# A change to a kernel

A Trainium2 kernel in raw Bass. Each change is traced through the code before it is run; then its result is given, and at the end why.

## The inputs

From the reference program:

~~~python
D_MODEL = 1024
BATCH = 1
SEQ = 256
DEPTH = 2
RET_HEADS = 4
RET_DK = 128
RET_DV = 128
GDN_HEADS = 4
GDN_DK = 128
GDN_DV = 128
CONV_K = 4
CHUNK = 64
ROPE_BASE = 10000.0
N_BRANCH = 2
BRANCH_W = 512
D_FF = 2816
N_EXPERTS = 8
TOP_K = 2
MOE_BLOCK = 256
EPS = 1e-6
N_DENSE = (DEPTH + 1) // 2
N_MOE = DEPTH // 2
RET_QK_W = RET_HEADS * RET_DK
RET_V_W = RET_HEADS * RET_DV
GDN_QK_W = GDN_HEADS * GDN_DK
GDN_V_W = GDN_HEADS * GDN_DV
CONV_CH = 2 * GDN_QK_W + GDN_V_W
IN_SPLITS = (RET_QK_W, RET_QK_W, RET_V_W, RET_V_W, CONV_CH, GDN_V_W, GDN_HEADS, GDN_HEADS, D_MODEL, D_MODEL)
IN_COLS = sum(IN_SPLITS)
kernel_name = 'hybrid_retention_gdn_moe_block'
_drawn_inputs = setup_inputs
def setup_inputs(seed: int = 0) -> dict:
    key = jax.random.key(seed)
    ks = jax.random.split(key, 20)
    f32 = jnp.float32
    def nrm(k, shape, fan_in):
        return jax.random.normal(k, shape, f32) * (fan_in ** -0.5)
    def gain(k, shape):
        return 1.0 + 0.02 * jax.random.normal(k, shape, f32)
    x = jax.random.normal(ks[0], (BATCH, SEQ, D_MODEL), f32)
    norm_mix = gain(ks[1], (DEPTH, D_MODEL))
    w_in = nrm(ks[2], (DEPTH, D_MODEL, IN_COLS), D_MODEL)
    conv_w = nrm(ks[3], (DEPTH, CONV_K, CONV_CH), CONV_K)
    a_log = jnp.log(jax.random.uniform(ks[4], (DEPTH, GDN_HEADS), f32, minval=1.0, maxval=16.0))
    dt = jnp.exp(jax.random.uniform(ks[5], (DEPTH, GDN_HEADS), f32, minval=math.log(1e-3), maxval=math.log(1e-1)))
    dt_bias = dt + jnp.log(-jnp.expm1(-dt))
    gdn_norm = gain(ks[6], (DEPTH, GDN_DV))
    w_branch = nrm(ks[7], (DEPTH, N_BRANCH, BRANCH_W, D_MODEL), BRANCH_W)
    w_out = nrm(ks[8], (DEPTH, D_MODEL, D_MODEL), D_MODEL)
    norm_ffn = gain(ks[9], (DEPTH, D_MODEL))
    dense_w_gate = nrm(ks[10], (N_DENSE, D_MODEL, D_FF), D_MODEL)
    dense_w_up = nrm(ks[11], (N_DENSE, D_MODEL, D_FF), D_MODEL)
    dense_w_down = nrm(ks[12], (N_DENSE, D_FF, D_MODEL), D_FF)
    router = nrm(ks[13], (N_MOE, D_MODEL, N_EXPERTS), D_MODEL)
    moe_w_gate = nrm(ks[14], (N_MOE, N_EXPERTS, D_MODEL, D_FF), D_MODEL)
    moe_w_up = nrm(ks[15], (N_MOE, N_EXPERTS, D_MODEL, D_FF), D_MODEL)
    moe_w_down = nrm(ks[16], (N_MOE, N_EXPERTS, D_FF, D_MODEL), D_FF)
    final_norm = gain(ks[17], (D_MODEL,))
    return {'x': x, 'norm_mix': norm_mix, 'w_in': w_in, 'conv_w': conv_w, 'a_log': a_log, 'dt_bias': dt_bias,
            'gdn_norm': gdn_norm, 'w_branch': w_branch, 'w_out': w_out, 'norm_ffn': norm_ffn,
            'dense_w_gate': dense_w_gate, 'dense_w_up': dense_w_up, 'dense_w_down': dense_w_down,
            'router': router, 'moe_w_gate': moe_w_gate, 'moe_w_up': moe_w_up, 'moe_w_down': moe_w_down,
            'final_norm': final_norm}
def setup_inputs(seed=0):
    import zlib
    import numpy as np
    out = dict(_drawn_inputs(seed))
    spreads = {}
    factors = {}
    for name, (base, spread) in spreads.items():
        noise = np.random.default_rng([zlib.crc32(name.encode()), seed]).standard_normal(out[name].shape)
        drawn = base * np.exp(spread * noise) if base else spread * noise
        out[name] = __import__('jax').numpy.asarray(drawn.astype(out[name].dtype))
    for name, factor in factors.items():
        out[name] = (out[name] * factor).astype(out[name].dtype)
    return out
~~~

## The kernel

This version passes the check below. Parts that the changes do not touch are left out, as marked.

~~~python
import math
from contextlib import ExitStack
import numpy as np
import concourse.bass as bass
from concourse import mybir
DM = 1024
SEQ = 256
DEPTH = 2
H = 4
DH = 128
CONV_K = 4
DFF = 2816
NEXP = 8
EPS = 1e-6
IN_COLS = 6152
P = 128
NT = SEQ // P
KD = DM // P
TH = NT * H
COL_RQ, COL_RK, COL_RV, COL_RG, COL_CONV, COL_GZ, COL_AB, COL_GATE = 0, 512, 1024, 1536, 2048, 3584, 4096, 4104
UNIT = 2048
SLOTS = 11
FF_CHUNK = 256
NCHUNK = DFF // FF_CHUNK
PASS_UNITS = 3 * NCHUNK
assert PASS_UNITS % SLOTS == 0
CONV_GROUPS = 3
FILL_GROUPS = [COL_RQ, COL_RK, COL_RV, COL_RG, COL_GZ]
GATE_GROUPS = 4
MIX_UNITS = 2 * (CONV_GROUPS + len(FILL_GROUPS) + GATE_GROUPS) + 4 + 4
LAYER0_UNITS = MIX_UNITS + PASS_UNITS
STATIC_UNITS = LAYER0_UNITS + MIX_UNITS
LEVELS = [1, 2, 4, 8, 16, 32, 64]
C_ID, C_ONE, C_TRI, C_MASK = 0, 128, 256, 384
C_ROT = C_MASK + 128 * len(LEVELS)
C_DEC = C_ROT + NT * 256
C_LOW = C_DEC + H * 256
# ... lines 38 to 44 stand in the diff
    i = np.arange(P)[None, :]
    c[:, C_ID:C_ID + P] = (i == j)
    c[:, C_ONE:C_ONE + P] = 1.0
    c[:, C_TRI:C_TRI + P] = (j <= i)
# ... lines 49 to 67 left out
    c[:, C_LOW:C_LOW + NEXP * NEXP] = (e[None, :] < e[:, None]).reshape(1, -1)
    c[:, C_IOTA:C_IOTA + P] = i
    return c
def build(nc, x, norm_mix, w_in, conv_w, a_log, dt_bias, gdn_norm, w_branch, w_out, norm_ffn,
# ... lines 72 to 77 stand in the diff
    ctx = ExitStack()
    with ctx:
        def sb(name, *shape):
            return ctx.enter_context(nc.sbuf_tensor(name, [P, *shape], f32))
        def sem(name):
            return ctx.enter_context(nc.semaphore(name))
# ... lines 84 to 89 stand in the diff
        par = sb("par", P)
        wab = sb("wab", DEPTH, KD, 8)
        wrt = sb("wrt", KD, NEXP)
# ... lines 93 to 98 stand in the diff
        work = sb("work", 4, TH * P)
        attnT = sb("attnT", TH, P)
        prod = qkvT[:, 8:12, :].rearrange("p a b -> p (a b)").rearrange("p (a b) -> p a b", b=P)
        umask = sb("umask", TH, P)
        rT = sb("rT", 2, H, SEQ)
        rv = sb("rv", NT, H * DH)
        rgs = sb("rgs", NT, H * DH)
        gzs = sb("gzs", NT, H * DH)
        st0 = umask[:, :, :].rearrange("p a b -> p (a b)").rearrange("p (h n) -> p h n", h=H)
# ... lines 108 to 133 stand in the diff
        at = [0]
        def small(n):
            at[0] += n
# ... lines 137 to 140 left out
        gx, nx, e1, den, s1, s2, poly, sp = (small(TH) for _ in range(8))
# ... lines 142 to 147 left out
        rqsq = small(TH)
        logit, rank, sel = small(NT * NEXP), small(NT * NEXP), small(NT * NEXP)
        gw = small(NT * NEXP)
# ... lines 151 to 158 stand in the diff
        ps = [ctx.enter_context(nc.psum_tensor(f"ps{n}", [P, 512], f32)) for n in range(8)]
        def quad(ap, n=4):
            return ap.rearrange("p (a b) -> p a b", a=n)
        def over(ap, n):
            return ap.unsqueeze(2).to_broadcast([P, ap.shape[1], n])
# ... lines 164 to 179 left out
        S = {name: sem("s_" + name) for name in PER_LAYER}
        N_CONST = 11
        s_const = sem("s_const")
        s_fnorm = sem("s_fnorm")
        s_zero = sem("s_zero")
        s_par_ps = sem("s_par_ps")
        s_par = sem("s_par")
        s_ea = sem("s_ea")
        unit_used = sem("unit_used")
        loaded = [sem(f"loaded{n}") for n in range(SLOTS)]
        dve_chain = sem("dve_chain")
        pool_chain = sem("pool_chain")
        ffn_th = sem("ffn_th")
        ffn_a1 = sem("ffn_a1")
        ffn_act = sem("ffn_act")
        ffn_drained = sem("ffn_drained")
        gcur_ready = sem("gcur_ready")
        pcur_ready = sem("pcur_ready")
# ... lines 198 to 210 stand in the diff
        router_ps = sem("router_ps")
        router_e = sem("router_e")
        router_in = sem("router_in")
        s_fin_ss = sem("s_fin_ss")
        s_fin_rs = sem("s_fin_rs")
        s_final = sem("s_final")
        s_out = sem("s_out")
        def upto(layer, name, k):
            assert 0 <= k < PER_LAYER[name], (name, k)
            return layer * PER_LAYER[name] + k + 1
        def unit(i):
            return ring[:, i % SLOTS, :]
# ... lines 223 to 242 left out
        def pass_order():
            o = []
            for c in range(NCHUNK):
                o += [("gate", c), ("up", c)]
# ... lines 247 to 252 stand in the diff
                return wd(cols).rearrange("(j p) n -> p j n", p=P)
            return (wg if kind == "gate" else wu)(cols).rearrange("(k p) n -> p k n", p=P)
        block = ctx.enter_context(nc.Block())
        @block.sync
        def _(sp):
            for dst, src in [
# ... lines 259 to 266 left out
                    (alog[:, :], a_log.rearrange("(o l) n -> o (l n)", o=1).to_broadcast([P, DEPTH * H])),
                    (dtb[:, :], dt_bias.rearrange("(o l) n -> o (l n)", o=1).to_broadcast([P, DEPTH * H])),
                    (gnorm[:, :, :].rearrange("p l n -> p (l n)"),
# ... lines 270 to 277 stand in the diff
            for layer in range(DEPTH):
                for src in mixer_units(layer):
                    load(i, src)
# ... lines 281 to 287 left out
            def expert_round(rnd):
                with sp.Fori(0, NEXP) as e:
                    for j, (kind, c) in enumerate(pass_order()):
# ... lines 291 to 299 stand in the diff
                expert_round(1)
            for t in range(NT):
                sp.wait_ge(s_final, t + 1)
                sp.dma_start(out[0, t * P:(t + 1) * P, :], hs[:, t, :]).then_inc(s_out, 16)
            sp.wait_ge(s_out, 16 * NT)
        @block.tensor
        def _(pe):
            mm = nc.tensor.matmul
            used = [0]
            def arrived(i):
                pe.wait_ge(loaded[i % SLOTS], 16 * (i // SLOTS + 1))
            def w(layer, name, k):
                pe.wait_ge(S[name], upto(layer, name, k))
# ... lines 313 to 320 left out
            def proj_block(layer, i, t, bank):
# ... lines 322 to 324 left out
                for k in range(KD):
                    m = mm(ps[bank][:, :], hnT[:, k, t * P:(t + 1) * P], block_of(i + k // 4)[:, k % 4, :],
                           start=(k == 0), stop=(k == KD - 1))
                    if t == 1 and k in (3, 7):
                        m.then_inc(unit_used, 1)
                    elif k == KD - 1:
                        m.then_inc(S["proj_first"], 1)
            def mixer(layer, base):
# ... lines 333 to 528 left out
                for r in range(2):
# ... lines 530 to 532 left out
                    for n in range(2):
# ... lines 534 to 540 left out
                        last.then_inc(unit_used, 1)
# ... lines 542 to 549 left out
                for n in range(4):
# ... lines 551 to 553 left out
                    for k in (2 * n, 2 * n + 1):
                        for t in range(NT):
                            for f in range(2):
                                last = mm(ps[4 + 2 * t + f][:, :], hnT[:, k, t * P:(t + 1) * P],
                                          v[:, k % 2, f * 512:(f + 1) * 512], start=(k == 0), stop=(k == KD - 1))
# ... lines 559 to 586 stand in the diff
                    for t in range(NT):
                        last = mm(ps[6 + k // 4][:, (k % 4) * P:(k % 4 + 1) * P], hs[:, t, k * P:(k + 1) * P],
                                  gsel[:, t, :], start=(t == 0), stop=(t == NT - 1))
                    if k % 4 == 3:
                        last.then_inc(xg_ps, 1)
                for t in range(NT):
                    last = nc.tensor.transpose(ps[1][:, t * P:(t + 1) * P], gsel[:, t, :], ident)
                last.then_inc(gt_ps, 1)
# ... lines 595 to 639 stand in the diff
                        last = mm(ps[4 - 2 * t + f][:, :], gselT[:, t, :], y_sb[:, f * 512:(f + 1) * 512],
# ... lines 641 to 653 stand in the diff
            norm_transposes(0, 1)
            w(0, "hnT_ready", 7)
            dense_pass(MIX_UNITS)
# ... lines 657 to 669 left out
            mm(ps[0][:, 2 * NEXP:3 * NEXP], ones, selm[:, NEXP:2 * NEXP], start=False, stop=True).then_inc(pos_ps, 1)
# ... lines 671 to 675 left out
        def _(act):
            go = nc.scalar.activation
            def w(layer, name, k):
                act.wait_ge(S[name], upto(layer, name, k))
            def scale_rows(layer, n):
                for t in range(NT):
                    w(layer, "rstd", n)
                    go(hs[:, t, :], h[:, t, :], ACT.Copy, scale=rs[:, t:t + 1]).then_inc(S["hs_ready"], 1)
            def mixer(layer, base):
# ... lines 685 to 687 left out
                go(tb, ps[6][:, 0:16].rearrange("p (t n) -> p t n", t=NT)[:, :, 4:8], ACT.Tanh,
                   scale=0.5).then_inc(S["gat_e"], 1)
                for g in range(CONV_GROUPS):
                    act.wait_ge(unit_used, base + 2 * g + 2)
                    for ct in range(4):
                        col = 32 + layer * 48 + 3 * 12 + 4 * g + ct
                        go(qkvT[:, 4 * g + ct, :], ps[2 * g + ct // 2][:, (ct % 2) * SEQ:(ct % 2 + 1) * SEQ],
                           ACT.Copy, scale=par[:, col:col + 1]).then_inc(S["tap0"], 1)
# ... lines 696 to 698 left out
                    go(th[:, :, :].rearrange("p a b -> p (a b)"),
                       qkvT[:, 4 * g:4 * g + 4, :].rearrange("p a b -> p (a b)"), ACT.Tanh,
                       scale=0.5).then_inc(S["th_conv"], 1)
# ... lines 702 to 711 left out
                def filler():
# ... lines 713 to 719 left out
                    else:
                        act.wait_ge(unit_used, base + 2 * CONV_GROUPS + 2 * g + 2)
                    if g == 2:
                        go(rv[:, t, :], ps[t][:, :], ACT.Copy).then_inc(S["rv_done"], 1)
                    else:
                        n = 2 * (g - 3) + t
                        w(layer, "rope_done" if g == 3 else "rg_done", 3 if g == 3 else t)
                        go(th[:, t, :], ps[t][:, :], ACT.Tanh, scale=0.5).then_inc(S["th_g"], 1)
                for lv in range(1, len(LEVELS)):
                    for t in range(NT):
# ... lines 730 to 733 left out
                        go(prod[:, 4 * t:4 * t + 4, :].rearrange("p a b -> p (a b)"), ps[2 + t][:, :],
                           ACT.Copy).then_inc(S["p_ready"], 1)
# ... lines 736 to 738 left out
                go(vnew[:, 0, :], ps[2][:, :], ACT.Copy).then_inc(S["vn_ready"], 1)
                w(layer, "rqT_ps", 0)
                go(rT[:, 0, 0:2, :], quad(ps[0][:, :], 2), ACT.Copy)
                go(rT[:, 0, 2:4, :], quad(ps[1][:, :], 2), ACT.Copy).then_inc(S["rqT_ready"], 1)
                w(layer, "st_ps", 0)
                go(state[:, :, :], quad(ps[3][:, :]), ACT.Copy).then_inc(S["st_ready"], 1)
                w(layer, "rkT_ps", 0)
                go(rT[:, 1, 0:2, :], quad(ps[4][:, :], 2), ACT.Copy)
                go(rT[:, 1, 2:4, :], quad(ps[5][:, :], 2), ACT.Copy).then_inc(S["rkT_ready"], 1)
                w(layer, "vn_ps", 1)
                go(vnew[:, 1, :], ps[4][:, :], ACT.Copy).then_inc(S["vn_ready"], 1)
                w(layer, "go_ps", 1)
                for g in range(GATE_GROUPS):
                    for t in range(NT):
                        if t == 0:
                            w(layer, "proj_first", 5 + g)
                        else:
                            act.wait_ge(unit_used, base + 2 * (CONV_GROUPS + len(FILL_GROUPS) + g) + 2)
                        go(gates[:, t, g * 512:(g + 1) * 512], ps[2 + t][:, :], ACT.Tanh,
                           scale=0.5).then_inc(S["gate_done"], 1)
                for r in range(2):
                    w(layer, "rt_ps", r)
                    go(rT[:, r, 0:2, :], quad(ps[4 + 2 * r][:, :], 2), ACT.Copy)
                    go(rT[:, r, 2:4, :], quad(ps[5 + 2 * r][:, :], 2), ACT.Copy).then_inc(S["rt_ready"], 1)
# ... lines 763 to 805 stand in the diff
            mixer(0, 0)
            scale_rows(0, 1)
# ... lines 808 to 816 stand in the diff
            with act.If(act.value_load(over_i[0:1, 0:1], min_val=0, max_val=1)):
                expert_round(1)
        @block.gpsimd
        def _(pool):
# ... lines 821 to 826 left out
            def w(layer, name, k):
                pool.wait_ge(S[name], upto(layer, name, k))
# ... lines 829 to 832 left out
            def mixer(layer, base):
                rstd(layer, 0)
                w(layer, "g_ready", 0)
                tt(einv, tiled(tri, TH), over(gcol, P), ALU.mult).then_inc(S["trig_ready"], 1)
# ... lines 837 to 844 left out
                tt(umask[:, :, :], tiled(ident, TH), over(cneg, P), ALU.mult).then_inc(S["diagc_ready"], 1)
# ... lines 846 to 871 left out
        def _(dve):
            V = nc.vector
            tt, tsc, stt = V.tensor_tensor, V.tensor_scalar, V.scalar_tensor_tensor
# ... lines 875 to 881 left out
            def w(layer, name, k):
                dve.wait_ge(S[name], upto(layer, name, k))
# ... lines 884 to 888 left out
            def norm(layer, n):
                sumsq(S["sumsq"])
                for m in range(4):
                    w(layer, "hT_ps", 4 * n + m)
                    col = 16 * n + layer * KD + 2 * m
                    sig(tt(hnT[:, 2 * m:2 * m + 2, :], quad(ps[m][:, :], 2), over(par[:, col:col + 2], SEQ),
                           ALU.mult), "hnT_ready")
            def mixer(layer, base):
# ... lines 897 to 923 left out
                for g in range(CONV_GROUPS):
                    for s in range(1, CONV_K):
                        for ct in range(4):
# ... lines 927 to 929 left out
                            col = 32 + layer * 48 + (3 - s) * 12 + n
# ... lines 931 to 995 left out
                def filler():
# ... lines 997 to 1001 left out
                    if g < 2:
# ... lines 1003 to 1009 left out
                        dst = rrot[:, g, t, :]
# ... lines 1011 to 1016 left out
                    else:
                        n = 2 * (g - 3) + t
                        w(layer, "th_g", n)
                        dst, name = (rgs, "rg_done") if g == 3 else (gzs, "gz_half")
# ... lines 1021 to 1076 left out
                dve.wait_ge(unit_used, base + MIX_UNITS - 6)
# ... lines 1078 to 1083 left out
                dve.wait_ge(unit_used, base + MIX_UNITS - 4)
# ... lines 1085 to 1091 left out
                    sig(tt(hs[:, t, :], gates[:, t, 0:DM], gates[:, t, DM:2 * DM], ALU.add), "m_ready")
                dve.wait_ge(unit_used, base + MIX_UNITS)
                for t in range(NT):
                    for f in range(2):
# ... lines 1096 to 1151 stand in the diff
                    for f in range(2):
                        c = slice(f * 512, (f + 1) * 512)
                        last = stt(h[:, t, c], ps[4 - 2 * t + f][:, :], gcur[:, t:t + 1], h[:, t, c],
                                   ALU.mult, ALU.add)
# ... lines 1156 to 1168 stand in the diff
            mixer(0, 0)
            norm(0, 1)
            dense_pass(MIX_UNITS)
# ... lines 1172 to 1186 left out
            tt(p0, tv[:, :, 1], tv[:, :, 0], ALU.subtract).then_inc(router_in, 1)
# ... lines 1188 to 1190 left out
            link(tt(p1, pd, p0, ALU.mult))
            link(tsc(sel, rank, 0.0, None, ALU.is_equal))
            link(tt(quad(gw, NT), quad(sel, NT), over(p0, NEXP), ALU.mult))
# ... lines 1194 to 1199 stand in the diff
            dve.wait_ge(pos_ps, 1)
            pv = quad(posm, NT)[:, :, 0:NEXP]
            link(tt(pv, quad(ps[0][:, 0:NT * NEXP], NT), quad(selm, NT), ALU.mult))
            tsc(posm, posm, -1.0, None, ALU.add).then_inc(moe_drained, 1)
# ... lines 1204 to 1206 left out
            V.tensor_copy(over_i[:, :], over_f).then_inc(over_ready, 1)
# ... lines 1208 to 1214 left out
            for t in range(NT):
                stt(hs[:, t, :], h[:, t, :], rs[:, t:t + 1], fnorm, ALU.mult, ALU.mult).then_inc(s_final, 1)
# ... lines 1217 to 1231 left out
~~~

## The check

Each version is built for the chip and then run in the instruction-level simulator with its race detector on. The run must end, and the outputs must be finite and agree with the reference within bounds. A version can fail by a data race, a semaphore race, a deadlock, NaN or inf, wrong values, a read of memory that it has not written, or a refusal by the build. The simulator fills memory that was never written with NaN and refuses most reads of bytes that still belong to an earlier tile.

## Change 1, to the kernel above

~~~diff
--- before.py
+++ after.py
@@ -38,7 +38,8 @@
 C_IOTA = C_LOW + NEXP * NEXP
 C_COLS = C_IOTA + P
 ROUNDS = 2
-NGATHER = NEXP + 1
+SPLITS = 3
+assert PASS_UNITS % SPLITS == 0
 def shape_constants():
     c = np.zeros((P, C_COLS), np.float32)
     j = np.arange(P)[:, None]
@@ -72,6 +73,7 @@
           dense_w_gate, dense_w_up, dense_w_down, router, moe_w_gate, moe_w_up, moe_w_down,
           final_norm, consts, out):
     f32 = mybir.dt.float32
+    f32r = mybir.dt.float32r
     ALU = mybir.AluOpType
     ACT = mybir.ActivationFunctionType
     AX = mybir.AxisListType
@@ -84,6 +86,7 @@
         ring = sb("ring", SLOTS, UNIT)
         h = sb("h", NT, DM)
         hs = sb("hs", NT, DM)
+        hnT_at = [nc.sbuf_base]
         hnT = sb("hnT", KD, SEQ)
         cst = sb("cst", C_COLS)
         rows = sb("rows", P)
@@ -93,6 +96,9 @@
         alog = sb("alog", DEPTH * H)
         dtb = sb("dtb", DEPTH * H)
         gnorm = sb("gnorm", DEPTH, DH)
+        sm = sb("sm", 640)
+        over_i = ctx.enter_context(nc.sbuf_tensor("over_i", [P, 1], mybir.dt.int32))
+        phase_base = nc.sbuf_base
         qkvT = sb("qkvT", 12, SEQ)
         th = sb("th", 2, 512)
         sq = sb("sq", 2, H, SEQ)
@@ -108,26 +114,44 @@
         st1 = sb("st1", H, P)
         bv = sb("bv", NT, H * DH)
         kdec = sb("kdec", H, DH)
-        sm = sb("sm", 640)
         decay, un, dinv, einv = (work[:, n, :].rearrange("p (a b) -> p a b", b=P) for n in range(4))
         vnew = work[:, 2, :].rearrange("p (t n) -> p t n", t=NT)
-        fnorm = work[:, 0, :]
         gates = work[:, :, :].rearrange("p a n -> p (a n)").rearrange("p (t n) -> p t n", t=NT)
         rrot = hs[:, :, :].rearrange("p a (b n) -> p a b n", b=NT)
         o_ret = sq[:, 0, :, :].rearrange("p a b -> p (a b)").rearrange("p (t n) -> p t n", t=NT)
         o_gdn = sq[:, 1, :, :].rearrange("p a b -> p (a b)").rearrange("p (t n) -> p t n", t=NT)
         state = sb("state", H, DH)
-        over_i = ctx.enter_context(nc.sbuf_tensor("over_i", [P, 1], mybir.dt.int32))
         rhs1 = prod[:, 0:4, :].rearrange("p a b -> p (a b)")
         qs_sb = prod[:, 4:8, :].rearrange("p a b -> p (a b)")
-        a1 = rT[:, :, :, :].rearrange("p a b c -> p (a b c)").rearrange("p (a n) -> p a n", n=512)
-        act_sb = a1[:, 2:4, :].rearrange("p a (j n) -> p a j n", j=2)
-        xgT = attnT
-        gsel = bv[:, 0, 0:NT * P].rearrange("p (t n) -> p t n", t=NT)
-        gselT = bv[:, 1, 0:NT * P].rearrange("p (t n) -> p t n", t=NT)
-        a_tok = rgs[:, 0, :].rearrange("p (b n) -> p b n", b=2)
-        actT = gzs[:, :, 0:2 * P].rearrange("p b (j n) -> p b j n", j=2)
-        y_sb = rv[:, :, :].rearrange("p a n -> p (a n)")
+        place = [phase_base]
+        def phase(name, dt, *shape, at=None):
+            if at is None:
+                at = place[0]
+                place[0] += 4 * int(np.prod(shape))
+            return nc.alloc_sbuf_tensor_at(name, [P, *shape], dt, offset=at)
+        w_hi = phase("w_hi", f32r, SPLITS, UNIT)
+        w_lo = phase("w_lo", f32r, SPLITS, UNIT)
+        th_f = phase("th_f", f32, 2, 2 * FF_CHUNK)
+        a1 = phase("a1", f32, 2, 2 * FF_CHUNK)
+        both = place[0]
+        x_hi = phase("x_hi", f32r, KD, SEQ)
+        x_lo = phase("x_lo", f32r, KD, SEQ)
+        dense_end = place[0]
+        place[0] = both
+        xg_hi = phase("xg_hi", f32r, KD, P)
+        xg_lo = phase("xg_lo", f32r, KD, P)
+        y_sb = phase("y_sb", f32, DM)
+        gsel = phase("gsel", f32, NT, P)
+        gselT = phase("gselT", f32, NT, P)
+        a_tok = phase("a_tok", f32, 2, FF_CHUNK)
+        assert max(dense_end, place[0]) <= nc.sbuf_usable_end
+        hn_at = hnT_at[0]
+        act_hi = phase("act_hi", f32r, 2, 2, SEQ, at=hn_at)
+        act_lo = phase("act_lo", f32r, 2, 2, SEQ, at=hn_at + 4 * 4 * SEQ)
+        actT_hi = phase("actT_hi", f32r, 2, 2, P, at=hn_at)
+        actT_lo = phase("actT_lo", f32r, 2, 2, P, at=hn_at + 4 * 4 * P)
+        fnorm_t = phase("fnorm_t", f32, DM, at=hn_at + 4 * 8 * P)
+        fnorm = fnorm_t[:, :]
         ident = cst[:, C_ID:C_ID + P]
         ones = cst[:, C_ONE:C_ONE + P]
         tri = cst[:, C_TRI:C_TRI + P]
@@ -151,8 +175,8 @@
         top = small(NT * 8)
         pd, p0, p1 = small(NT), small(NT), small(NT)
         gcur = small(NT)
-        posm = sm[:, at[0]:at[0] + NT * NGATHER]
-        at[0] += NT * NGATHER
+        posm = sm[:, at[0]:at[0] + NT * NEXP]
+        at[0] += NT * NEXP
         selm, pcur, cntm, over_f = small(NT * NEXP), small(NT), small(1), small(1)
         cmp1 = prod[:, 0, :].rearrange("p (t n) -> p t n", t=NT)
         cmp2 = prod[:, 1, :].rearrange("p (t n) -> p t n", t=NT)
@@ -198,13 +222,23 @@
         sel_ready = sem("sel_ready")
         pos_ps = sem("pos_ps")
         over_ready = sem("over_ready")
+        hi_ready = sem("hi_ready")
+        lo_ready = sem("lo_ready")
+        x_hi_ready = sem("x_hi_ready")
+        x_lo_ready = sem("x_lo_ready")
+        act_hi_ready = sem("act_hi_ready")
+        act_lo_ready = sem("act_lo_ready")
+        s_gain = sem("s_gain")
+        gained = sem("gained")
         g_built = sem("g_built")
         xg_ps = sem("xg_ps")
         gt_ps = sem("gt_ps")
-        xg_ready = sem("xg_ready")
+        xg_hi_ready = sem("xg_hi_ready")
+        xg_lo_ready = sem("xg_lo_ready")
         gt_ready = sem("gt_ready")
         aT_ps = sem("aT_ps")
-        aT_ready = sem("aT_ready")
+        aT_hi_ready = sem("aT_hi_ready")
+        aT_lo_ready = sem("aT_lo_ready")
         y_ready = sem("y_ready")
         sc_ps = sem("sc_ps")
         moe_drained = sem("moe_drained")
@@ -247,6 +281,8 @@
                 if c:
                     o.append(("down", c - 1))
             return o + [("down", NCHUNK - 1)]
+        def split_of(j):
+            return w_hi[:, j % SPLITS, :], w_lo[:, j % SPLITS, :]
         def pass_unit(wg, wu, wd, kind, c):
             cols = slice(c * FF_CHUNK, (c + 1) * FF_CHUNK)
             if kind == "down":
@@ -270,8 +306,11 @@
                      gdn_norm.rearrange("(o l) n -> o (l n)", o=1).to_broadcast([P, DEPTH * DH]))]:
                 sp.dma_start(dst, src).then_inc(s_const, 16)
             def load(i, src):
-                if i >= SLOTS:
-                    sp.wait_ge(unit_used, i - SLOTS + 1)
+                before = i - SLOTS
+                if MIX_UNITS <= before < LAYER0_UNITS:
+                    sp.wait_ge(lo_ready, before - MIX_UNITS + 1)
+                elif before >= 0:
+                    sp.wait_ge(unit_used, before + 1)
                 shape = unit(i).rearrange("p (k n) -> p k n", k=src.shape[1])
                 sp.dma_start(shape, src).then_inc(loaded[i % SLOTS], 16)
             i = 0
@@ -291,9 +330,10 @@
                         i = STATIC_UNITS + rnd * NEXP * PASS_UNITS + j
                         src = pass_unit(lambda s: moe_w_gate[0, e, :, s], lambda s: moe_w_up[0, e, :, s],
                                         lambda s: moe_w_down[0, e, s, :], kind, c)
-                        sp.wait_ge(unit_used, e * PASS_UNITS + (i - SLOTS + 1))
+                        sp.wait_ge(lo_ready, e * PASS_UNITS + ((1 + rnd * NEXP) * PASS_UNITS + j - SLOTS + 1))
                         shape = unit(i).rearrange("p (k n) -> p k n", k=src.shape[1])
                         sp.dma_start(shape, src).then_inc(loaded[i % SLOTS], 16)
+            sp.wait_ge(unit_used, STATIC_UNITS)
             expert_round(0)
             sp.wait_ge(over_ready, 1)
             with sp.If(sp.value_load(over_i[0:1, 0:1], min_val=0, max_val=1)):
@@ -559,28 +599,36 @@
                     last.then_inc(unit_used, 1)
                     i += 1
                 assert i == base + MIX_UNITS
+            def product(dst, xh, xl, yh, yl, start, stop):
+                mm(dst, xh, yh, start=start, stop=False)
+                mm(dst, xh, yl, start=False, stop=False)
+                return mm(dst, xl, yh, start=False, stop=stop)
             def dense_pass(base):
+                pe.wait_ge(x_lo_ready, 4)
                 for j, (kind, c) in enumerate(pass_order()):
-                    i = base + j
-                    arrived(i)
+                    pe.wait_ge(lo_ready, j + 1)
+                    wh, wl = split_of(j)
                     if kind == "down":
-                        pe.wait_ge(ffn_act, c + 1)
-                        v = unit(i).rearrange("p (j n) -> p j n", j=2)
+                        pe.wait_ge(act_lo_ready, c + 1)
+                        vh, vl = (v.rearrange("p (j n) -> p j n", j=2) for v in (wh, wl))
                         for jj in range(2):
                             for t in range(NT):
+                                tok = slice(t * P, (t + 1) * P)
                                 for f in range(2):
-                                    last = mm(ps[4 + 2 * t + f][:, :], act_sb[:, c % 2, jj, t * P:(t + 1) * P],
-                                              v[:, jj, f * 512:(f + 1) * 512],
-                                              start=(c == 0 and jj == 0), stop=(c == NCHUNK - 1 and jj == 1))
+                                    col = slice(f * 512, (f + 1) * 512)
+                                    last = product(ps[4 + 2 * t + f][:, :], act_hi[:, c % 2, jj, tok],
+                                                   act_lo[:, c % 2, jj, tok], vh[:, jj, col], vl[:, jj, col],
+                                                   c == 0 and jj == 0, c == NCHUNK - 1 and jj == 1)
                     else:
                         n = 2 * (c % 2) + (kind == "up")
                         if c >= 2:
                             pe.wait_ge(ffn_act, c - 1)
-                        v = unit(i).rearrange("p (k n) -> p k n", k=KD)
+                        vh, vl = (v.rearrange("p (k n) -> p k n", k=KD) for v in (wh, wl))
                         for jj in range(2):
+                            ff = slice(jj * P, (jj + 1) * P)
                             for k in range(KD):
-                                last = mm(ps[n][:, jj * SEQ:(jj + 1) * SEQ], v[:, k, jj * P:(jj + 1) * P],
-                                          hnT[:, k, :], start=(k == 0), stop=(k == KD - 1))
+                                last = product(ps[n][:, jj * SEQ:(jj + 1) * SEQ], vh[:, k, ff], vl[:, k, ff],
+                                               x_hi[:, k, :], x_lo[:, k, :], k == 0, k == KD - 1)
                     last.then_inc(unit_used, 1)
             def gather():
                 for k in range(KD):
@@ -595,45 +643,47 @@
             def transpose_act(q, c):
                 pe.wait_ge(ffn_act, q * NCHUNK + NCHUNK + c + 1)
                 if c >= 2:
-                    pe.wait_ge(aT_ready, q * NCHUNK + c - 1)
+                    pe.wait_ge(aT_lo_ready, q * NCHUNK + c - 1)
                 for jj in range(2):
                     last = nc.tensor.transpose(ps[6 + c % 2][:, jj * P:(jj + 1) * P],
                                                a_tok[:, c % 2, jj * P:(jj + 1) * P], ident)
                 last.then_inc(aT_ps, 1)
-            def expert_pass(rnd, e):
+            def expert_pass(rnd, e, final):
                 q = e + rnd * NEXP
-                g = e + rnd * NGATHER
-                pe.wait_ge(xg_ready, 2 * g + 2)
-                pe.wait_ge(gt_ready, g + 1)
+                pe.wait_ge(xg_lo_ready, 2 * q + 2)
+                pe.wait_ge(gt_ready, q + 1)
                 for j, (kind, c) in enumerate(pass_order()):
-                    i = STATIC_UNITS + rnd * NEXP * PASS_UNITS + j
                     if kind == "down" and c == NCHUNK - 1:
                         transpose_act(q, c)
-                    pe.wait_ge(loaded[i % SLOTS], e * (16 * PASS_UNITS // SLOTS) + 16 * (i // SLOTS + 1))
+                    pe.wait_ge(lo_ready, q * PASS_UNITS + PASS_UNITS + j + 1)
+                    wh, wl = split_of(j)
                     if kind == "down":
-                        pe.wait_ge(aT_ready, q * NCHUNK + c + 1)
+                        pe.wait_ge(aT_lo_ready, q * NCHUNK + c + 1)
                         if c == 0:
                             pe.wait_ge(moe_drained, q * 2 + 1)
-                        v = unit(i).rearrange("p (j n) -> p j n", j=2)
+                        vh, vl = (v.rearrange("p (j n) -> p j n", j=2) for v in (wh, wl))
                         for jj in range(2):
                             for f in range(2):
-                                last = mm(ps[4 + f][:, :], actT[:, c % 2, jj, :], v[:, jj, f * 512:(f + 1) * 512],
-                                          start=(c == 0 and jj == 0), stop=(c == NCHUNK - 1 and jj == 1))
+                                col = slice(f * 512, (f + 1) * 512)
+                                last = product(ps[4 + f][:, :], actT_hi[:, c % 2, jj, :], actT_lo[:, c % 2, jj, :],
+                                               vh[:, jj, col], vl[:, jj, col],
+                                               c == 0 and jj == 0, c == NCHUNK - 1 and jj == 1)
                     else:
                         n = 2 * (c % 2) + (kind == "up")
                         if kind == "gate":
                             pe.wait_ge(ffn_act, q * NCHUNK + NCHUNK + c - 1)
                             if c == 1:
                                 pe.wait_ge(moe_drained, q * 2 + 1)
-                        v = unit(i).rearrange("p (k n) -> p k n", k=KD)
+                        vh, vl = (v.rearrange("p (k n) -> p k n", k=KD) for v in (wh, wl))
                         for k in range(KD):
-                            last = mm(ps[n][:, 0:FF_CHUNK], xgT[:, k, :], v[:, k, :],
-                                      start=(k == 0), stop=(k == KD - 1))
+                            last = product(ps[n][:, 0:FF_CHUNK], xg_hi[:, k, :], xg_lo[:, k, :],
+                                           vh[:, k, :], vl[:, k, :], k == 0, k == KD - 1)
                     last.then_inc(unit_used, 1)
                     if kind == "gate" and c:
                         transpose_act(q, c - 1)
-                pe.wait_ge(g_built, g + 2)
-                gather()
+                if not final:
+                    pe.wait_ge(g_built, q + 2)
+                    gather()
                 pe.wait_ge(y_ready, q + 1)
                 for t in range(NT):
                     for f in range(2):
@@ -641,13 +691,12 @@
                                   start=True, stop=True)
                     last.then_inc(sc_ps, 1)
             def expert_round(rnd):
-                pe.wait_ge(g_built, rnd * NGATHER + 1)
-                if rnd:
-                    pe.wait_ge(xg_ready, 2 * NGATHER)
-                    pe.wait_ge(gt_ready, NGATHER)
+                pe.wait_ge(gained, 2)
+                pe.wait_ge(g_built, rnd * NEXP + 1)
                 gather()
-                with pe.Fori(0, NEXP) as e:
-                    expert_pass(rnd, e)
+                with pe.Fori(0, NEXP - 1) as e:
+                    expert_pass(rnd, e, False)
+                expert_pass(rnd, NEXP - 1, True)
             pe.wait_ge(s_const, 16 * N_CONST)
             nc.tensor.transpose(ps[7][:, 0:P], rows[:, :], ident).then_inc(s_par_ps, 1)
             mixer(0, 0)
@@ -763,43 +812,85 @@
                 for m in range(4):
                     w(layer, "mT_ps", m)
                     go(hnT[:, 2 * m:2 * m + 2, :], quad(ps[m][:, :], 2), ACT.Copy).then_inc(S["mT_ready"], 1)
+            def split_high(it, off, j, load_value):
+                act.wait_ge(loaded[(MIX_UNITS + j) % SLOTS], load_value)
+                act.wait_ge(unit_used, off + (j - SPLITS + 1))
+                go(split_of(j)[0], unit(MIX_UNITS + j), ACT.Copy).then_inc(hi_ready, 1)
+            def dense_load_value(j):
+                return 16 * ((MIX_UNITS + j) // SLOTS + 1)
+            def expert_load_value(q, j):
+                return q * (16 * PASS_UNITS // SLOTS) + 16 * ((STATIC_UNITS + j) // SLOTS + 1)
             def dense_pass(base):
-                order = pass_order()
-                for c in range(NCHUNK):
-                    act.wait_ge(unit_used, base + order.index(("gate", c)) + 1)
-                    if c >= 2:
-                        act.wait_ge(ffn_a1, c - 1)
-                    go(th[:, c % 2, :], ps[2 * (c % 2)][:, :], ACT.Tanh, scale=0.5).then_inc(ffn_th, 1)
+                for m in range(4):
+                    w(0, "hnT_ready", 4 + m)
+                    go(x_hi[:, 2 * m:2 * m + 2, :], hnT[:, 2 * m:2 * m + 2, :], ACT.Copy).then_inc(x_hi_ready, 1)
+                for j in range(SPLITS):
+                    split_high(0, base, j, dense_load_value(j))
+                for j, (kind, c) in enumerate(pass_order()):
+                    if kind == "gate":
+                        act.wait_ge(unit_used, base + j + 1)
+                        if c >= 2:
+                            act.wait_ge(ffn_a1, c - 1)
+                        go(th_f[:, c % 2, :], ps[2 * (c % 2)][:, :], ACT.Tanh, scale=0.5).then_inc(ffn_th, 1)
+                    elif kind == "up":
+                        act.wait_ge(ffn_act, c + 1)
+                        if c == 0:
+                            act.wait_ge(x_lo_ready, 4)
+                        if c >= 2:
+                            act.wait_ge(unit_used, base + pass_order().index(("down", c - 2)) + 1)
+                        go(act_hi[:, c % 2, :, :].rearrange("p j n -> p (j n)"), a1[:, c % 2, :],
+                           ACT.Copy).then_inc(act_hi_ready, 1)
+                    if j + SPLITS < PASS_UNITS:
+                        split_high(0, base, j + SPLITS, dense_load_value(j + SPLITS))
             def copy_actT(q, c):
                 act.wait_ge(aT_ps, q * NCHUNK + c + 1)
                 if c >= 2:
                     act.wait_ge(unit_used, q * PASS_UNITS + STATIC_UNITS + pass_order().index(("down", c - 2)) + 1)
-                go(actT[:, c % 2, :, :], quad(ps[6 + c % 2][:, 0:2 * P], 2), ACT.Copy).then_inc(aT_ready, 1)
+                go(actT_hi[:, c % 2, :, :], quad(ps[6 + c % 2][:, 0:2 * P], 2), ACT.Copy).then_inc(aT_hi_ready, 1)
+            def copy_gathered(g):
+                for m in range(2):
+                    act.wait_ge(xg_ps, g * 2 + m + 1)
+                    go(xg_hi[:, 4 * m:4 * m + 4, :], quad(ps[6 + m][:, :]), ACT.Copy).then_inc(xg_hi_ready, 1)
             def copy_gselT(g):
                 act.wait_ge(gt_ps, g + 1)
-                go(gselT, quad(ps[1][:, 0:NT * P], NT), ACT.Copy).then_inc(gt_ready, 1)
-            def expert_pass(rnd, e):
+                go(gselT[:, :, :], quad(ps[1][:, 0:NT * P], NT), ACT.Copy).then_inc(gt_ready, 1)
+            def expert_pass(rnd, e, final):
                 q = e + rnd * NEXP
                 off = q * PASS_UNITS + STATIC_UNITS
-                order = pass_order()
-                for c in range(NCHUNK):
-                    act.wait_ge(unit_used, off + order.index(("gate", c)) + 1)
-                    act.wait_ge(ffn_a1, q * NCHUNK + NCHUNK + c - 1)
-                    go(th[:, c % 2, 0:FF_CHUNK], ps[2 * (c % 2)][:, 0:FF_CHUNK], ACT.Tanh,
-                       scale=0.5).then_inc(ffn_th, 1)
-                    if c:
-                        copy_actT(q, c - 1)
-                copy_actT(q, NCHUNK - 1)
-                act.wait_ge(unit_used, off + PASS_UNITS)
-                for f in range(2):
-                    last = go(y_sb[:, f * 512:(f + 1) * 512], ps[4 + f][:, :], ACT.Copy)
-                last.then_inc(y_ready, 1)
+                for j, (kind, c) in enumerate(pass_order()):
+                    if kind == "gate":
+                        act.wait_ge(unit_used, off + j + 1)
+                        act.wait_ge(ffn_a1, q * NCHUNK + NCHUNK + c - 1)
+                        go(th_f[:, c % 2, 0:FF_CHUNK], ps[2 * (c % 2)][:, 0:FF_CHUNK], ACT.Tanh,
+                           scale=0.5).then_inc(ffn_th, 1)
+                        if c:
+                            copy_actT(q, c - 1)
+                    elif (kind, c) == ("down", NCHUNK - 2):
+                        copy_actT(q, NCHUNK - 1)
+                    elif (kind, c) == ("down", NCHUNK - 1):
+                        act.wait_ge(unit_used, off + PASS_UNITS)
+                        for f in range(2):
+                            last = go(y_sb[:, f * 512:(f + 1) * 512], ps[4 + f][:, :], ACT.Copy)
+                        last.then_inc(y_ready, 1)
+                        if not final:
+                            copy_gathered(q + 1)
+                    if j + SPLITS < PASS_UNITS:
+                        split_high(q + 1, off, j + SPLITS, expert_load_value(q, j + SPLITS))
+                    elif not final:
+                        jn = j + SPLITS - PASS_UNITS
+                        split_high(q + 2, off + PASS_UNITS, jn, expert_load_value(q + 1, jn))
                 act.wait_ge(sc_ps, q * 2 + 2)
-                copy_gselT(e + (rnd * NGATHER + 1))
+                if not final:
+                    copy_gselT(q + 1)
             def expert_round(rnd):
-                copy_gselT(rnd * NGATHER)
-                with act.Fori(0, NEXP) as e:
-                    expert_pass(rnd, e)
+                q = rnd * NEXP
+                copy_gathered(q)
+                for j in range(SPLITS):
+                    split_high(q + 1, q * PASS_UNITS + STATIC_UNITS, j, expert_load_value(q, j))
+                copy_gselT(q)
+                with act.Fori(0, NEXP - 1) as e:
+                    expert_pass(rnd, e, False)
+                expert_pass(rnd, NEXP - 1, True)
             act.wait_ge(s_const, 16 * N_CONST)
             go(ea, alog[:, :], ACT.Exp).then_inc(s_ea, 1)
             act.wait_ge(s_par, 1)
@@ -808,9 +899,9 @@
             dense_pass(MIX_UNITS)
             mixer(1, LAYER0_UNITS)
             scale_rows(1, 1)
-            act.wait_ge(S["m_ready"], upto(1, "m_ready", 1))
+            act.dma_start(y_sb[:, :], norm_ffn[1:2, :].to_broadcast([P, DM])).then_inc(s_gain, 16)
+            act.wait_ge(router_in, 1)
             act.dma_start(fnorm, final_norm.rearrange("(o n) -> o n", o=1).to_broadcast([P, DM])).then_inc(s_fnorm, 16)
-            act.wait_ge(router_in, 1)
             go(pd, p0, ACT.Exp).then_inc(router_e, 1)
             expert_round(0)
             act.wait_ge(over_ready, 1)
@@ -1096,56 +1187,89 @@
                         c = slice(f * 512, (f + 1) * 512)
                         sig(stt(h[:, t, c], ps[4 + 2 * t + f][:, :], 0.5, h[:, t, c], ALU.mult, ALU.add), "h_upd")
                 w(layer, "h_upd", 3)
+            def split_low(it, off, j):
+                dve.wait_ge(hi_ready, it * PASS_UNITS + (j + 1))
+                dve.wait_ge(unit_used, off + (j - SPLITS + 1))
+                wh, wl = split_of(j)
+                tt(wl, unit(MIX_UNITS + j), wh.bitcast(f32), ALU.subtract).then_inc(lo_ready, 1)
             def dense_pass(base):
-                order = pass_order()
-                for c in range(NCHUNK):
+                for m in range(4):
+                    dve.wait_ge(x_hi_ready, m + 1)
+                    w(0, "hnT_ready", 4 + m)
+                    tt(x_lo[:, 2 * m:2 * m + 2, :], hnT[:, 2 * m:2 * m + 2, :],
+                       x_hi[:, 2 * m:2 * m + 2, :].bitcast(f32), ALU.subtract).then_inc(x_lo_ready, 1)
+                for j in range(SPLITS):
+                    split_low(0, base, j)
+                for j, (kind, c) in enumerate(pass_order()):
                     b = c % 2
-                    dve.wait_ge(ffn_th, c + 1)
-                    stt(a1[:, b, :], th[:, b, :], 1.0, ps[2 * b][:, :], ALU.add, ALU.mult).then_inc(ffn_a1, 1)
-                    dve.wait_ge(ffn_a1, c + 1)
-                    dve.wait_ge(unit_used, base + order.index(("up", c)) + 1)
-                    if c >= 2:
-                        dve.wait_ge(unit_used, base + order.index(("down", c - 2)) + 1)
-                    stt(act_sb[:, b, :, :].rearrange("p j n -> p (j n)"), a1[:, b, :], 0.5, ps[2 * b + 1][:, :],
-                        ALU.mult, ALU.mult).then_inc(ffn_act, 1)
+                    if kind == "gate":
+                        dve.wait_ge(ffn_th, c + 1)
+                        if c >= 2:
+                            dve.wait_ge(act_lo_ready, c - 1)
+                        stt(a1[:, b, :], th_f[:, b, :], 1.0, ps[2 * b][:, :], ALU.add, ALU.mult).then_inc(ffn_a1, 1)
+                    elif kind == "up":
+                        dve.wait_ge(ffn_a1, c + 1)
+                        dve.wait_ge(unit_used, base + j + 1)
+                        stt(a1[:, b, :], a1[:, b, :], 0.5, ps[2 * b + 1][:, :],
+                            ALU.mult, ALU.mult).then_inc(ffn_act, 1)
+                        dve.wait_ge(act_hi_ready, c + 1)
+                        dve.wait_ge(ffn_act, c + 1)
+                        tt(act_lo[:, b, :, :].rearrange("p j n -> p (j n)"), a1[:, b, :],
+                           act_hi[:, b, :, :].rearrange("p j n -> p (j n)").bitcast(f32),
+                           ALU.subtract).then_inc(act_lo_ready, 1)
+                    if j + SPLITS < PASS_UNITS:
+                        split_low(0, base, j + SPLITS)
                 dve.wait_ge(unit_used, base + PASS_UNITS)
                 for t in range(NT):
                     for f in range(2):
                         c = slice(f * 512, (f + 1) * 512)
                         tt(h[:, t, c], h[:, t, c], ps[4 + 2 * t + f][:, :], ALU.add).then_inc(ffn_drained, 1)
                 dve.wait_ge(ffn_drained, 4)
-            def build_gsel(g, e):
+            def build_gsel(q, e):
                 V.tensor_copy(pcur.unsqueeze(2), quad(posm, NT)[:, :, bass.ds(e, 1)]).then_inc(pcur_ready, 1)
-                dve.wait_ge(pcur_ready, g + 1)
+                dve.wait_ge(pcur_ready, q + 1)
                 for t in range(NT):
                     last = tsc(gsel[:, t, :], cst[:, C_IOTA:C_IOTA + P], pcur[:, t:t + 1], None, ALU.is_equal)
                 last.then_inc(g_built, 1)
-            def copy_gathered(g):
+            def low_gathered(q):
                 for m in range(2):
-                    dve.wait_ge(xg_ps, g * 2 + m + 1)
-                    col = 16 + KD + 4 * m
-                    tt(xgT[:, 4 * m:4 * m + 4, :], quad(ps[6 + m][:, :]), over(par[:, col:col + 4], P),
-                       ALU.mult).then_inc(xg_ready, 1)
-            def expert_pass(rnd, e):
+                    dve.wait_ge(xg_hi_ready, q * 2 + m + 1)
+                    tt(xg_lo[:, 4 * m:4 * m + 4, :], quad(ps[6 + m][:, :]),
+                       xg_hi[:, 4 * m:4 * m + 4, :].bitcast(f32), ALU.subtract).then_inc(xg_lo_ready, 1)
+            def low_actT(q, c):
+                dve.wait_ge(aT_hi_ready, q * NCHUNK + c + 1)
+                tt(actT_lo[:, c % 2, :, :], quad(ps[6 + c % 2][:, 0:2 * P], 2),
+                   actT_hi[:, c % 2, :, :].bitcast(f32), ALU.subtract).then_inc(aT_lo_ready, 1)
+            def expert_pass(rnd, e, final):
                 q = e + rnd * NEXP
-                g = e + (rnd * NGATHER + 1)
                 off = q * PASS_UNITS + STATIC_UNITS
-                order = pass_order()
                 V.tensor_copy(gcur.unsqueeze(2), quad(gw, NT)[:, :, bass.ds(e, 1)]).then_inc(gcur_ready, 1)
-                for c in range(NCHUNK):
+                for j, (kind, c) in enumerate(pass_order()):
                     b = c % 2
-                    dve.wait_ge(ffn_th, q * NCHUNK + NCHUNK + c + 1)
-                    stt(a1[:, b, 0:FF_CHUNK], th[:, b, 0:FF_CHUNK], 1.0, ps[2 * b][:, 0:FF_CHUNK],
-                        ALU.add, ALU.mult).then_inc(ffn_a1, 1)
-                    dve.wait_ge(ffn_a1, q * NCHUNK + NCHUNK + c + 1)
-                    dve.wait_ge(unit_used, off + order.index(("up", c)) + 1)
-                    if c >= 2:
-                        dve.wait_ge(aT_ps, q * NCHUNK + c - 1)
-                    stt(a_tok[:, b, :], a1[:, b, 0:FF_CHUNK], 0.5, ps[2 * b + 1][:, 0:FF_CHUNK],
-                        ALU.mult, ALU.mult).then_inc(ffn_act, 1)
-                dve.wait_ge(gt_ps, g)
-                build_gsel(g, e + 1)
-                copy_gathered(g)
+                    if kind == "gate":
+                        dve.wait_ge(ffn_th, q * NCHUNK + NCHUNK + c + 1)
+                        stt(a1[:, b, 0:FF_CHUNK], th_f[:, b, 0:FF_CHUNK], 1.0, ps[2 * b][:, 0:FF_CHUNK],
+                            ALU.add, ALU.mult).then_inc(ffn_a1, 1)
+                        if c:
+                            low_actT(q, c - 1)
+                    elif kind == "up":
+                        dve.wait_ge(ffn_a1, q * NCHUNK + NCHUNK + c + 1)
+                        dve.wait_ge(unit_used, off + j + 1)
+                        if c >= 2:
+                            dve.wait_ge(aT_ps, q * NCHUNK + c - 1)
+                        stt(a_tok[:, b, :], a1[:, b, 0:FF_CHUNK], 0.5, ps[2 * b + 1][:, 0:FF_CHUNK],
+                            ALU.mult, ALU.mult).then_inc(ffn_act, 1)
+                        if c == NCHUNK - 1 and not final:
+                            dve.wait_ge(gt_ps, q + 1)
+                            build_gsel(q + 1, e + 1)
+                    elif c == NCHUNK - 2:
+                        low_actT(q, NCHUNK - 1)
+                    elif c == NCHUNK - 1 and not final:
+                        low_gathered(q + 1)
+                    if j + SPLITS < PASS_UNITS:
+                        split_low(q + 1, off, j + SPLITS)
+                    elif not final:
+                        split_low(q + 2, off + PASS_UNITS, j + SPLITS - PASS_UNITS)
                 dve.wait_ge(gcur_ready, q + 1)
                 for t in range(NT):
                     dve.wait_ge(sc_ps, q * 2 + t + 1)
@@ -1156,13 +1280,17 @@
                     last.then_inc(moe_drained, 1)
                 dve.wait_ge(moe_drained, q * 2 + 3)
             def expert_round(rnd):
+                q = rnd * NEXP
                 if rnd:
                     link(tsc(posm, posm, -float(P), None, ALU.add))
-                    dve.wait_ge(gt_ps, NGATHER)
-                build_gsel(rnd * NGATHER, 0)
-                copy_gathered(rnd * NGATHER)
-                with dve.Fori(0, NEXP) as e:
-                    expert_pass(rnd, e)
+                    dve.wait_ge(gt_ps, NEXP)
+                build_gsel(q, 0)
+                low_gathered(q)
+                for j in range(SPLITS):
+                    split_low(q + 1, q * PASS_UNITS + STATIC_UNITS, j)
+                with dve.Fori(0, NEXP - 1) as e:
+                    expert_pass(rnd, e, False)
+                expert_pass(rnd, NEXP - 1, True)
             dve.wait_ge(s_par_ps, 1)
             V.tensor_copy(par[:, :], ps[7][:, 0:P]).then_inc(s_par, 1)
             dve.wait_ge(s_par, 1)
@@ -1194,6 +1322,9 @@
             link(tsc(sel, rank, 1.0, None, ALU.is_equal))
             link(tt(quad(sel, NT), quad(sel, NT), over(p1, NEXP), ALU.mult))
             link(tt(gw, gw, sel, ALU.add))
+            dve.wait_ge(s_gain, 16)
+            for t in range(NT):
+                tt(hs[:, t, :], hs[:, t, :], y_sb[:, :], ALU.mult).then_inc(gained, 1)
             tsc(selm, rank, 1.0, None, ALU.is_le).then_inc(sel_ready, 1)
             dve.wait_ge(sel_ready, 1)
             link(V.memset(posm, 0.0))
~~~

### Trace

1. Hunks in order.
   - Constants: `NGATHER` goes; `SPLITS = 3` and f32r arrive.
   - Layout: `sm` and `over_i` move ahead of `phase_base`. `w_hi`, `w_lo`, `th_f`, `a1`, `x_*`, `xg_*`, `y_sb`, `gsel`, `gselT`, `a_tok` overlay the mixer buffers. `act_*`, `actT_*`, `fnorm_t` overlay `hnT`.
   - `posm` shrinks. New semaphores cover hi/lo, gain and gather.
   - Sync: ring reuse for pass units waits on `lo_ready`, with a new `unit_used` wait of `STATIC_UNITS` before round 0.
   - Tensor: three products per matmul, waiting on `lo_ready`; the last expert is peeled.
   - Scalar: `split_high`, `copy_gathered`, `copy_actT`; DMAs of gain and fnorm.
   - Vector: `split_low`, `low_gathered`, `low_actT`, and the gain multiply of `hs`.

2. Overlay sizes. `w_hi` and `w_lo` are 3·2048·4 = 24576 bytes each, `th_f` and `a1` 4096 each: 57344. Dense adds 8192 + 8192, experts 4096·3 + 1024·2 + 2048 = 16384; both end at 73728. The mixer buffers from `qkvT` to `state` sum to 79872, so the overlay adds no space.

3. `hnT` overlay. It is 8192 bytes. `act_hi` takes 4096 and `act_lo` 4096; `actT_hi` and `actT_lo` 2048 each; fnorm starts at 4096. Could `act_hi` overwrite `hnT` before it is split? `if c == 0: act.wait_ge(x_lo_ready, 4)` closes this for the first write. The fnorm DMA follows `act.wait_ge(router_in, 1)`, incremented after the top-2 subtraction; the router matmuls that feed it are in left-out lines.

4. Gain. `y_sb` is filled by a DMA after `scale_rows(1, 1)`, whose `w(layer, "rstd", n)` comes after layer 1's `h_upd`. Vector waits `s_gain` 16 and multiplies `hs`; PE waits `gained` 2 before gathering. The transposes that read the old `hs` finished before `norm`'s `hT_ps` waits. No conflict appears.

5. Dense pass, semaphores. Order: gate0, up0, gate1, up1, down0, gate2, and so on, with up c at 3c and down c−2 at 3c−2. At j=0 scalar waits `unit_used` 33, does the tanh, then split 3 waits `unit_used` 33. At j=1 it waits `ffn_act` 1, which vector raises after `ffn_a1` 1 and `unit_used` 34. Vector's `act_hi_ready` 1 then comes from the same scalar step. PE at j=3 needs split 3, already issued at step 0. At c=2 vector waits `act_lo_ready` 1 before reusing `a1[0]`, and scalar waits down 0 before `act_hi[0]`. No cycle is found here.

6. Dense pass, ring. `MIX_UNITS` = 2·(3+5+4)+8 = 32, so unit j is in slot (32+j)%11 = (10+j)%11. `split_high` reads `unit(MIX_UNITS + j)` and waits 16·((32+j)//11+1). For j=0: slot 10, value 48, from units 10, 21, 32. That matches. Reload waits `lo_ready` of the unit displaced, which follows both readers.

7. Product operands. `start` is set only on the first of the three matmuls and `stop` only on the last. Each PSUM destination is at most 512 columns, one bank. The second half `jj=1` of a gate bank clears the written bits of a finished group, whose data the Trainium skill's PSUM page says remain. The sum hi·hi + hi·lo + lo·hi is the intended one.

8. Expert ring: does the same slot formula serve? Sync writes `unit(i)` with `i = STATIC_UNITS + rnd * NEXP * PASS_UNITS + j`. `STATIC_UNITS` = 32+33+32 = 97, and 97%11 = 9, so expert unit j lands in slot (9+j)%11. Both `split_high` and `split_low` read `unit(MIX_UNITS + j)`, slot (10+j)%11. The difference is `LAYER0_UNITS` = 65, and 65%11 = 10, not 0. The loop strides of 33 and 264 are multiples of 11 and change nothing. The readers are one slot too far.

9. First trips for q=0.
   - j=0: the wait is `loaded[10]` ≥ 16·(97//11+1) = 144. Slot 10 took units 10, 21, …, 87, eight loads = 128, and unit 98 makes 144. The wait ends with unit 98 present, which is up 0, not gate 0. The weights are wrong.
   - j=1: the wait is `loaded[0]` ≥ 16·(98//11+1) = 144. Slot 0 took units 0, 11, …, 88, nine loads = 144 already. The wait is met by mixer unit 88, while unit 99 is also sent to slot 0 (its completion gives 160).

10. Is unit 99's DMA ordered against that read? Sync's `lo_ready` wait for j=2 is 33+2−11+1 = 25, met since the dense pass gave 33; the earlier one is `unit_used` 97. Neither depends on the expert's split. Scalar knows only that unit 98's DMA finished, and the Trainium skill's DMA page says two DMAs on one engine are not ordered by completion. Nobody waits for `loaded[0]` at 160 before j=12 (16·(109//11+1) = 160). So the ACT Copy at j=1 and the vector subtraction after it read `ring[:, 0, :]` with nothing ordering them against the DMA write. The same recurs wherever (98+j)%11 = 0: j=1, 12, 23.

11. Middle and last trips. At j=10 slot 9 waits 160, met by unit j=11; consistent but shifted. At j=32 slot 9 waits q·48 + 16·(129//11+1) = 48q+192. Slot 9 gets 128, then three loads per expert: 128+48(q+1) = 48q+176. The missing 16 is the next expert's j=0, available for q<7 (its reload needs `lo_ready` of j=22). For q=7 it needs 528 while only 512 arrive; round 1 loads wait on `over_ready`, which the router sets, but run only inside the `If`. Without overflow the last split hangs.

12. Rest, briefly. `xg_ps` and `gt_ps` counts, now one per q, agree: `copy_gathered(q+1)` waits 2q+3 and 2q+4. `build_gsel` waits `gt_ps` q+1 before rewriting `gsel`. `y_sb` is rewritten only after `unit_used` off+33, after the scatter of the previous expert (`sc_ps`).

13. Ranking. The ring shift is one fault with three effects: an unordered read against a load at expert 0's j=1, wrong weights throughout, and a hang at expert 7. The unordered access is reached first and does not depend on the schedule, since no wait joins the two. A data race on the ring is the forecast; a hang at the last expert would be the runner-up.

Verdict before the run: it fails with a data race (chance of passing: 3 in 100).

### Result

The version was refused by the build.

~~~text
AssertionError: SBUF tensor w_hi_49 offset=148676 not aligned to 32
  line 1360, in kernel: build(nc, *args, o)
  line 132, in build: w_hi = phase("w_hi", f32r, SPLITS, UNIT)
  line 131, in phase: return nc.alloc_sbuf_tensor_at(name, [P, *shape], dt, offset=at)
~~~

## Trying a fix

The message refuses `w_hi` at offset 148676, which is 32·4646 + 4. The moved `over_i` is one int32 per partition, so `phase_base = nc.sbuf_base`, read right after it, lies 4 bytes past a multiple of 32. `phase` passes that on; every size it adds is a multiple of 32, so the later tensors from `place` would be refused too. The base must be rounded up once. The offsets from `hnT` come before `over_i`. Behind the refusal stands the ring fault of step 8: expert unit j lies in slot (97+j)%11, but both splits read (32+j)%11, while the load values are computed from 97. The experts' split calls, including those for the next expert, must therefore name `STATIC_UNITS`; the dense calls keep `MIX_UNITS`. Both are mended here, since the refusal only hides the second.

~~~diff
--- before.py
+++ after.py
@@ -99,5 +99,5 @@
         sm = sb("sm", 640)
         over_i = ctx.enter_context(nc.sbuf_tensor("over_i", [P, 1], mybir.dt.int32))
-        phase_base = nc.sbuf_base
+        phase_base = (nc.sbuf_base + 31) // 32 * 32
         qkvT = sb("qkvT", 12, SEQ)
         th = sb("th", 2, 512)
@@ -813,8 +813,8 @@
                     w(layer, "mT_ps", m)
                     go(hnT[:, 2 * m:2 * m + 2, :], quad(ps[m][:, :], 2), ACT.Copy).then_inc(S["mT_ready"], 1)
-            def split_high(it, off, j, load_value):
-                act.wait_ge(loaded[(MIX_UNITS + j) % SLOTS], load_value)
+            def split_high(it, off, j, load_value, first=MIX_UNITS):
+                act.wait_ge(loaded[(first + j) % SLOTS], load_value)
                 act.wait_ge(unit_used, off + (j - SPLITS + 1))
-                go(split_of(j)[0], unit(MIX_UNITS + j), ACT.Copy).then_inc(hi_ready, 1)
+                go(split_of(j)[0], unit(first + j), ACT.Copy).then_inc(hi_ready, 1)
             def dense_load_value(j):
                 return 16 * ((MIX_UNITS + j) // SLOTS + 1)
@@ -876,8 +876,8 @@
                             copy_gathered(q + 1)
                     if j + SPLITS < PASS_UNITS:
-                        split_high(q + 1, off, j + SPLITS, expert_load_value(q, j + SPLITS))
+                        split_high(q + 1, off, j + SPLITS, expert_load_value(q, j + SPLITS), STATIC_UNITS)
                     elif not final:
                         jn = j + SPLITS - PASS_UNITS
-                        split_high(q + 2, off + PASS_UNITS, jn, expert_load_value(q + 1, jn))
+                        split_high(q + 2, off + PASS_UNITS, jn, expert_load_value(q + 1, jn), STATIC_UNITS)
                 act.wait_ge(sc_ps, q * 2 + 2)
                 if not final:
@@ -887,5 +887,5 @@
                 copy_gathered(q)
                 for j in range(SPLITS):
-                    split_high(q + 1, q * PASS_UNITS + STATIC_UNITS, j, expert_load_value(q, j))
+                    split_high(q + 1, q * PASS_UNITS + STATIC_UNITS, j, expert_load_value(q, j), STATIC_UNITS)
                 copy_gselT(q)
                 with act.Fori(0, NEXP - 1) as e:
@@ -1188,9 +1188,9 @@
                         sig(stt(h[:, t, c], ps[4 + 2 * t + f][:, :], 0.5, h[:, t, c], ALU.mult, ALU.add), "h_upd")
                 w(layer, "h_upd", 3)
-            def split_low(it, off, j):
+            def split_low(it, off, j, first=MIX_UNITS):
                 dve.wait_ge(hi_ready, it * PASS_UNITS + (j + 1))
                 dve.wait_ge(unit_used, off + (j - SPLITS + 1))
                 wh, wl = split_of(j)
-                tt(wl, unit(MIX_UNITS + j), wh.bitcast(f32), ALU.subtract).then_inc(lo_ready, 1)
+                tt(wl, unit(first + j), wh.bitcast(f32), ALU.subtract).then_inc(lo_ready, 1)
             def dense_pass(base):
                 for m in range(4):
@@ -1268,7 +1268,7 @@
                         low_gathered(q + 1)
                     if j + SPLITS < PASS_UNITS:
-                        split_low(q + 1, off, j + SPLITS)
+                        split_low(q + 1, off, j + SPLITS, STATIC_UNITS)
                     elif not final:
-                        split_low(q + 2, off + PASS_UNITS, j + SPLITS - PASS_UNITS)
+                        split_low(q + 2, off + PASS_UNITS, j + SPLITS - PASS_UNITS, STATIC_UNITS)
                 dve.wait_ge(gcur_ready, q + 1)
                 for t in range(NT):
@@ -1288,5 +1288,5 @@
                 low_gathered(q)
                 for j in range(SPLITS):
-                    split_low(q + 1, q * PASS_UNITS + STATIC_UNITS, j)
+                    split_low(q + 1, q * PASS_UNITS + STATIC_UNITS, j, STATIC_UNITS)
                 with dve.Fori(0, NEXP - 1) as e:
                     expert_pass(rnd, e, False)
~~~

The base becomes 148704, and all `phase` offsets are multiples of 32. The overlay ends at 222432, still short of the mixer buffers' end. With `STATIC_UNITS`, each expert split waits on the slot that it reads, and its last wait at expert 7 is met by that expert's own load. The main risk left is an overlay clash with a mixer buffer whose last reader stands in a left-out line. A pass is somewhat more likely than not. Chance of passing: 62 in 100.

The patched version passed the check.

The run confirms that the build takes the new placements and that the patched version passes, though it was not run on a chip. The patch cures the alignment fault and keeps the whole change, for 28 bytes of padding. The ring hunks mend the slot shift of step 8, but no run tested them alone or met that fault. The clash of buffers that the forecast feared did not appear. No other printed place needs the same rounding.

## Why change 1 failed

The deciding rule comes from the message: a tensor placed at an explicit SBUF offset, as `phase` places these with `alloc_sbuf_tensor_at(name, [P, *shape], dt, offset=at)`, must start at a multiple of 32. The build checks this at the placement, before any instruction runs.

Before the change `over_i` was allocated after `state`, and no printed tensor was placed by `alloc_sbuf_tensor_at`, so nothing took the odd end of `over_i` as an address.

On a chip. The build refuses this version, so no program exists and nothing reaches a chip.

The trace in hindsight. Step 2 added up the overlay's bytes but never asked where it starts. The Trainium skill's SBUF page asks operands for element alignment, which a base 4 bytes past a multiple of 32 meets for 4-byte types.

Steps 8 to 11 recount correctly: the ring shift is a real fault of this version, though no run reached it, since the build stops first. The patched version hands `STATIC_UNITS` to both splits in the expert calls. Step 13 ranked a race at run time first without testing whether the build accepts the new allocations.

Step 5's "up c at 3c" fails for c = 0 alone, since up 0 is j = 1. The conclusion is unaffected.

To carry over. When a change places SBUF tensors at hand-computed offsets, check every offset modulo 32, the first included, as well as the total, above all when the base is read just after a tensor of a few bytes.
